# FFN activation transpose: staging buffers moved into the hi/lo slots, and explicit queue ordering of the transposing DMAs and their copies

A Trainium2 kernel in Tile, reviewed for correctness before it was run.

## The reference

~~~python
import math
import jax, jax.numpy as jnp
from jax import lax
import numpy as np
D_MODEL = 1024
BATCH = 1
SEQ = 256
DEPTH = 2
GRID_W = 64
NA_HEADS = 8
NA_HEAD_DIM = 64
NA_WIN_ROWS = 8
NA_WIN_COLS = 16
NA_QCOL_BLOCK = NA_WIN_COLS
NA_KCOL_BLOCK = 2 * NA_WIN_COLS
SW_HEADS = 8
SW_KV_HEADS = 2
SW_HEAD_DIM = 64
SW_WINDOW = 128
SW_BLOCK = 128
REL_BUCKETS = 32
REL_MAX_DIST = 128
D_FF = 2816
N_BRANCHES = 2
EPS = 1e-6
NEG = -1e30
NA_WIDTH = NA_HEADS * NA_HEAD_DIM
SW_Q_WIDTH = SW_HEADS * SW_HEAD_DIM
SW_KV_WIDTH = SW_KV_HEADS * SW_HEAD_DIM
IN_WIDTH = 3 * NA_WIDTH + SW_Q_WIDTH + 2 * SW_KV_WIDTH + N_BRANCHES * D_MODEL
kernel_name = "hybrid_natten_swa_macaron_encoder"
def rms_norm(x, g):
    xf = x.astype(jnp.float32)
    y = xf * lax.rsqrt(jnp.mean(xf * xf, axis=-1, keepdims=True) + EPS)
    return (y * g.astype(jnp.float32)).astype(x.dtype)
def swiglu(x, w_gate, w_up, w_down):
    return (jax.nn.silu(x @ w_gate) * (x @ w_up)) @ w_down
def t5_bucket(rel):
    nb = REL_BUCKETS // 2
    max_exact = nb // 2
    n = np.abs(rel)
    large = max_exact + (np.log(np.maximum(n, 1) / max_exact)
                         / np.log(REL_MAX_DIST / max_exact) * (nb - max_exact)).astype(np.int32)
    large = np.minimum(large, nb - 1)
    return ((rel > 0) * nb + np.where(n < max_exact, n, large)).astype(np.int32)
def neighbourhood_attention(q, k, v, rpb):
    B, S, H, dh = q.shape
    rows = S // GRID_W
    kr = min(NA_WIN_ROWS, rows)
    ncb = GRID_W // NA_QCOL_BLOCK
    r = np.arange(rows)
    row_start = np.clip(r - kr // 2, 0, rows - kr)
    key_rows = row_start[:, None] + np.arange(kr)
    cb = np.arange(ncb)
    kcol_start = np.clip(cb * NA_QCOL_BLOCK - NA_WIN_COLS // 2, 0, GRID_W - NA_KCOL_BLOCK)
    key_cols = kcol_start[:, None] + np.arange(NA_KCOL_BLOCK)
    key_idx = (key_rows[:, None, :, None] * GRID_W + key_cols[None, :, None, :])
    key_idx = key_idx.reshape(rows, ncb, kr * NA_KCOL_BLOCK)
    kg = k[:, key_idx]
    vg = v[:, key_idx]
    qb = q.reshape(B, rows, ncb, NA_QCOL_BLOCK, H, dh)
    s = jnp.einsum('brcqhd,brckhd->bhrcqk', qb, kg).astype(jnp.float32) / math.sqrt(dh)
    q_cols = cb[:, None] * NA_QCOL_BLOCK + np.arange(NA_QCOL_BLOCK)
    q_col_start = np.clip(q_cols - NA_WIN_COLS // 2, 0, GRID_W - NA_WIN_COLS)
    kc = key_cols[:, None, :]
    col_ok = (kc >= q_col_start[..., None]) & (kc < q_col_start[..., None] + NA_WIN_COLS)
    row_idx = key_rows - r[:, None] + NA_WIN_ROWS - 1
    col_idx = np.clip(kc - q_cols[..., None] + NA_WIN_COLS - 1, 0, 2 * NA_WIN_COLS - 2)
    bias = rpb[:, row_idx[:, None, None, :, None], col_idx[None, :, :, None, :]]
    bias = bias.reshape(H, rows, ncb, NA_QCOL_BLOCK, kr * NA_KCOL_BLOCK)
    mask = np.broadcast_to(col_ok[None, :, :, None, :],
                           (rows, ncb, NA_QCOL_BLOCK, kr, NA_KCOL_BLOCK))
    mask = mask.reshape(rows, ncb, NA_QCOL_BLOCK, kr * NA_KCOL_BLOCK)
    s = jnp.where(mask, s + bias.astype(jnp.float32), NEG)
    p = jax.nn.softmax(s, axis=-1)
    o = jnp.einsum('bhrcqk,brckhd->brcqhd', p.astype(v.dtype), vg)
    return o.reshape(B, S, H * dh)
def sliding_window_gqa(q, k, v, rel_bias, sink):
    B, S, _, dh = q.shape
    nb = S // SW_BLOCK
    rep = SW_HEADS // SW_KV_HEADS
    qb = q.reshape(B, nb, SW_BLOCK, SW_KV_HEADS, rep, dh)
    pad = ((0, 0), (SW_BLOCK, SW_BLOCK), (0, 0), (0, 0))
    kp = jnp.pad(k, pad).reshape(B, nb + 2, SW_BLOCK, SW_KV_HEADS, dh)
    vp = jnp.pad(v, pad).reshape(B, nb + 2, SW_BLOCK, SW_KV_HEADS, dh)
    kb = jnp.concatenate([kp[:, :-2], kp[:, 1:-1], kp[:, 2:]], axis=2)
    vb = jnp.concatenate([vp[:, :-2], vp[:, 1:-1], vp[:, 2:]], axis=2)
    s = jnp.einsum('bnqgrd,bnkgd->bgrnqk', qb, kb).astype(jnp.float32) / math.sqrt(dh)
    a = np.arange(SW_BLOCK)[:, None]
    j = np.arange(3 * SW_BLOCK)[None, :]
    rel = j - SW_BLOCK - a
    kpos = (np.arange(nb)[:, None, None] - 1) * SW_BLOCK + j[None]
    mask = (np.abs(rel)[None] <= SW_WINDOW) & (kpos >= 0) & (kpos < S)
    bias = rel_bias.astype(jnp.float32).reshape(SW_KV_HEADS, rep, 1, SW_BLOCK, 3 * SW_BLOCK)
    s = jnp.where(mask, s + bias, NEG)
    sink_b = sink.astype(jnp.float32).reshape(SW_KV_HEADS, rep, 1, 1, 1)
    m = jnp.maximum(s.max(axis=-1, keepdims=True), sink_b)
    e = jnp.exp(s - m)
    p = e / (e.sum(axis=-1, keepdims=True) + jnp.exp(sink_b - m))
    o = jnp.einsum('bgrnqk,bnkgd->bnqgrd', p.astype(v.dtype), vb)
    return o.reshape(B, S, SW_HEADS * dh)
def setup_inputs(seed: int = 0) -> dict:
    key = jax.random.key(seed)
    ks = jax.random.split(key, 24)
    L, D, F = DEPTH, D_MODEL, D_FF
    nrm = lambda k, shape, fan: jax.random.normal(k, shape, jnp.float32) * fan ** -0.5
    gain = lambda k, shape: 1.0 + 0.05 * jax.random.normal(k, shape, jnp.float32)
    return {
        "x": jax.random.normal(ks[0], (BATCH, SEQ, D), jnp.float32),
        "ffn1_norm": gain(ks[1], (L, D)),
        "ffn1_w_gate": nrm(ks[2], (L, D, F), D),
        "ffn1_w_up": nrm(ks[3], (L, D, F), D),
        "ffn1_w_down": nrm(ks[4], (L, F, D), F),
        "mix_norm": gain(ks[5], (L, D)),
        "w_in": nrm(ks[6], (L, D, IN_WIDTH), D),
        "b_gate": 0.01 * jax.random.normal(ks[7], (L, N_BRANCHES * D), jnp.float32),
        "na_q_norm": gain(ks[8], (L, NA_HEAD_DIM)),
        "na_k_norm": gain(ks[9], (L, NA_HEAD_DIM)),
        "na_rpb": 0.1 * jax.random.normal(ks[10], (L, NA_HEADS, 2 * NA_WIN_ROWS - 1, 2 * NA_WIN_COLS - 1), jnp.float32),
        "sw_q_norm": gain(ks[11], (L, SW_HEAD_DIM)),
        "sw_k_norm": gain(ks[12], (L, SW_HEAD_DIM)),
        "sw_sink": 0.5 * jax.random.normal(ks[13], (L, SW_HEADS), jnp.float32),
        "t5_rel_table": 0.1 * jax.random.normal(ks[14], (REL_BUCKETS, SW_HEADS), jnp.float32),
        "w_branch_na": nrm(ks[15], (L, NA_WIDTH, D), NA_WIDTH),
        "w_branch_sw": nrm(ks[16], (L, SW_Q_WIDTH, D), SW_Q_WIDTH),
        "w_out": nrm(ks[17], (L, D, D), D),
        "ffn2_norm": gain(ks[18], (L, D)),
        "ffn2_w_gate": nrm(ks[19], (L, D, F), D),
        "ffn2_w_up": nrm(ks[20], (L, D, F), D),
        "ffn2_w_down": nrm(ks[21], (L, F, D), F),
    }
def reference(x, ffn1_norm, ffn1_w_gate, ffn1_w_up, ffn1_w_down, mix_norm, w_in, b_gate,
              na_q_norm, na_k_norm, na_rpb, sw_q_norm, sw_k_norm, sw_sink, t5_rel_table,
              w_branch_na, w_branch_sw, w_out, ffn2_norm, ffn2_w_gate, ffn2_w_up, ffn2_w_down):
    B, S, D = x.shape
    rel = np.arange(3 * SW_BLOCK)[None, :] - SW_BLOCK - np.arange(SW_BLOCK)[:, None]
    t5_bias = jnp.transpose(t5_rel_table[t5_bucket(rel)], (2, 0, 1))
    splits = np.cumsum([NA_WIDTH, NA_WIDTH, NA_WIDTH, SW_Q_WIDTH, SW_KV_WIDTH, SW_KV_WIDTH])
    for l in range(DEPTH):
        x = x + 0.5 * swiglu(rms_norm(x, ffn1_norm[l]), ffn1_w_gate[l], ffn1_w_up[l], ffn1_w_down[l])
        h = rms_norm(x, mix_norm[l])
        z = h @ w_in[l]
        qa, ka, va, qs, ks_, vs, zg = jnp.split(z, splits, axis=-1)
        qa = rms_norm(qa.reshape(B, S, NA_HEADS, NA_HEAD_DIM), na_q_norm[l])
        ka = rms_norm(ka.reshape(B, S, NA_HEADS, NA_HEAD_DIM), na_k_norm[l])
        va = va.reshape(B, S, NA_HEADS, NA_HEAD_DIM)
        o_na = neighbourhood_attention(qa, ka, va, na_rpb[l])
        qs = rms_norm(qs.reshape(B, S, SW_HEADS, SW_HEAD_DIM), sw_q_norm[l])
        ks_ = rms_norm(ks_.reshape(B, S, SW_KV_HEADS, SW_HEAD_DIM), sw_k_norm[l])
        vs = vs.reshape(B, S, SW_KV_HEADS, SW_HEAD_DIM)
        o_sw = sliding_window_gqa(qs, ks_, vs, t5_bias, sw_sink[l])
        g = jax.nn.sigmoid((zg + b_gate[l]).astype(jnp.float32)).astype(x.dtype)
        g = g.reshape(B, S, N_BRANCHES, D)
        merged = g[:, :, 0] * (o_na @ w_branch_na[l]) + g[:, :, 1] * (o_sw @ w_branch_sw[l])
        x = x + merged @ w_out[l]
        x = x + 0.5 * swiglu(rms_norm(x, ffn2_norm[l]), ffn2_w_gate[l], ffn2_w_up[l], ffn2_w_down[l])
    return x
_drawn_inputs = setup_inputs
def setup_inputs(seed=0):
    import zlib
    import numpy as np
    out = dict(_drawn_inputs(seed))
    spreads = {}
    factors = {'mix_norm': 3.535,
     'b_gate': 8.0,
     'na_q_norm': 7.693,
     'na_k_norm': 7.227,
     'na_rpb': 4.069,
     'sw_q_norm': 8.0,
     'sw_k_norm': 8.0,
     'sw_sink': 8.0,
     't5_rel_table': 6.912}
    for name, (base, spread) in spreads.items():
        noise = np.random.default_rng([zlib.crc32(name.encode()), seed]).standard_normal(out[name].shape)
        drawn = base * np.exp(spread * noise) if base else spread * noise
        out[name] = __import__('jax').numpy.asarray(drawn.astype(out[name].dtype))
    for name, factor in factors.items():
        out[name] = (out[name] * factor).astype(out[name].dtype)
    return out
~~~

## The kernel before

This version passed the check below.

~~~python
import math
from contextlib import ExitStack
import numpy as np
import concourse.bass as bass
import concourse.tile as tile
from concourse import mybir
from concourse.masks import make_identity
from concourse._compat import with_exitstack
F32 = mybir.dt.float32
F32R = mybir.dt.float32r
I32 = mybir.dt.int32
BF16 = mybir.dt.bfloat16
U16 = mybir.dt.uint16
AF = mybir.ActivationFunctionType
ALU = mybir.AluOpType
AX = mybir.AxisListType
PSUM = bass.MemoryType.PSUM
DRAM = bass.MemoryType.DRAM
P = 128
D = 1024
S = 256
L = 2
FF = 2816
T = S // P
KD = D // P
FC = 256
NFC = FF // FC
NH = 8
DH = 64
GW = 64
ROWS = S // GW
NRC = 31
NRR = 15
HB = NRR * NRC
T2W = 5 * NRC + GW
EPS = 1e-6
NEG = -1e30
RING = 6
RAW = 4
LAG = 3
NORM_LAG, QK_LAG, P_LAG, V_LAG, M_LAG = 4.0, 16, 10, 7.5, 5.5
MORE = {"Q1": 2, ("sw", 4): 1.5, ("na", 4): 2, ("na", 5): 1.5}
ORDER = ("Q0 Q1 K0 K1 q1 q0 a5 k0 a5 k1 a3 v0 a1 a5 v1 a3 g0 a1 a5 g1 a4 g2 a0 g3 a0 a4 g4 a1 a5 g5 a4 "
         "g6 a0 g7")
FMAX = 3.0e38
IN_W = 4352
HEAD = 128
PLAN = "SFGFGGFGGSS"
PREP = {3: 1, 5: 3, 7: 6}
PREP_FIRST = {5: 1, 7: 3, 8: 6}
NS = sum(kind != "S" for kind in PLAN)
@with_exitstack
def hybrid_encoder(ctx, tc, x, w_gu1, w_d1, w_in, b_gate, qk_gain, rpb, sink, t5,
                   w_bna, w_bsw, w_out, w_gu2, w_d2, c_mask, c_band, out):
    nc = tc.nc
    const = ctx.enter_context(tc.tile_pool(name="const", bufs=1))
    ring = ctx.enter_context(tc.tile_pool(name="ring", bufs=1))
    act = ctx.enter_context(tc.tile_pool(name="act", bufs=1))
    small = ctx.enter_context(tc.tile_pool(name="small", bufs=4))
    ps_g = ctx.enter_context(tc.tile_pool(name="ps_g", bufs=2, space=PSUM))
    ps_acc = ctx.enter_context(tc.tile_pool(name="ps_acc", bufs=1, space=PSUM))
    ps_tp = ctx.enter_context(tc.tile_pool(name="ps_tp", bufs=2, space=PSUM))
    dram = ctx.enter_context(tc.tile_pool(name="dram", bufs=1, space=DRAM))
    def pad(pool, name, nbytes):
        nc.vector.memset(pool.tile([P, nbytes // 4], F32, name=name, tag=name, bufs=1), 0.0)
    wide = act.tile([P, HEAD + D], F32, name="x0", tag="x0")
    gain = wide[:, :3 * L * KD].rearrange("p (n k) -> p n k", n=3 * L)
    xs = [wide[:, HEAD:], act.tile([P, D], F32, name="x1", tag="x1")]
    def fetch(t, h):
        if (t, h) == (0, 0):
            nc.sync.dma_start(wide[:, :HEAD + 512], x[:P, :HEAD + 512])
        else:
            nc.sync.dma_start(xs[t][:, h * 512:(h + 1) * 512],
                              x[t * P:(t + 1) * P, HEAD + h * 512:HEAD + (h + 1) * 512])
    fetch(0, 0)
    ident = const.tile([P, P], F32, name="ident")
    make_identity(nc, ident)
    ident_r = const.tile([P, P], F32R, name="ident_r")
    nc.vector.tensor_copy(ident_r, ident)
    mhalf = const.tile([P, 8], F32, name="mhalf")
    nc.vector.memset(mhalf, -0.5)
    warm = const.tile([P, 1], F32, name="warm")
    warmed = nc.scalar.activation(warm, ident[:, :1], AF.Silu)
    qkg = const.tile([P, L, 4], F32, name="qkg")
    mask = const.tile([P, GW], F32, name="mask")
    snk = const.tile([P, L * NH], F32, name="snk")
    nsnk = const.tile([P, L * NH], F32, name="nsnk")
    def constants():
        with tc.issue_after(rstd_done[0].ins):
            nc.gpsimd.dma_start(qkg, qk_gain)
            nc.gpsimd.dma_start(mask, c_mask)
            nc.gpsimd.dma_start(snk, bass.AP(tensor=sink.tensor, offset=sink.offset, ap=[[0, P], [1, L * NH]]))
    def scaled():
        for g in (0, 2):
            nc.vector.scalar_tensor_tensor(qkg[:, :, g + 1], qkg[:, :, g + 1], 1.0 / math.sqrt(DH), qkg[:, :, g],
                                           op0=ALU.mult, op1=ALU.mult)
        nc.vector.tensor_scalar(nsnk, snk, -1.0, None, op0=ALU.mult)
    pad(const, "pad_c", 416)
    blank = ring.tile([P, 2, 512], F32R, name="blank", tag="wl", bufs=RING)
    nc.vector.memset(blank[:, 0, :].bitcast(F32), 0.0)
    idle = ps_acc.tile([P, 512], F32, name="idle", tag="po")
    def warmup(n):
        for _ in range(n):
            nc.tensor.matmul(idle, blank[:, 0, :P], blank[:, 0, :], start=True, stop=True)
    chain = {}
    def linked(engine, emit):
        with ExitStack() as order:
            if engine in chain:
                order.enter_context(tc.issue_after(chain[engine].ins))
            inst = emit()
        if chain:
            chain[engine] = inst
        return inst
    def parts(r, nk=2, n=512):
        wh = ring.tile([P, 2, 512], F32R, name="wh", tag="wh", bufs=RING)
        wl = ring.tile([P, 2, 512], F32R, name="wl", tag="wl", bufs=RING)
        split_to(wh[:, :nk, :n], wl[:, :nk, :n], r)
        return wh, wl
    def load(src, nk, n):
        raw = ring.tile([P, 2, 512], F32, name="raw", tag="raw", bufs=RAW)
        r = raw[:, :nk, :n]
        nc.sync.dma_start(r, src)
        return parts(r, nk, n)
    def columns(w, l, c0, n, nk=KD):
        return [load(w[l, 2 * i * P:(2 * i + 2) * P, c0:c0 + n].rearrange("(k p) n -> p k n", p=P), 2, n)
                for i in range(nk // 2)]
    def rows(w, l, k):
        return load(w[l, k * P:(k + 1) * P, :].rearrange("p (h n) -> p h n", h=2), 2, 512)
    now = [0.0]
    later = []
    def defer(lag, key, fn):
        later.append((now[0] + lag, len(later), key, fn))
        later.sort(key=lambda e: e[0])
    def need(*keys):
        for e in [e for e in later if e[2] in keys]:
            later.remove(e)
            e[3]()
    def tick(cost):
        now[0] += cost
        while later and later[0][0] <= now[0]:
            later.pop(0)[3]()
    def three(ps, xh, xl, wh, wl, first, last):
        nc.tensor.matmul(ps, xh, wh, start=first, stop=False)
        nc.tensor.matmul(ps, xh, wl, start=False, stop=False)
        nc.tensor.matmul(ps, xl, wh, start=False, stop=last)
    def rsqrt(v, n):
        y = small.tile([P, 8], F32, name="rs_y", tag="rs_y")[:, :n]
        rstd_done[0] = nc.gpsimd.tensor_tensor(y, v, mhalf[:, :n], ALU.pow)
        return y
    def flipped(ap):
        step, n = ap.ap[-1]
        return bass.AP(tensor=ap.tensor, offset=ap.offset + step * (n - 1), ap=[*ap.ap[:-1], [-step, n]])
    last_hi = [None]
    def split_to(hi, lo, src):
        last_hi[0] = linked("act", lambda: nc.scalar.activation(hi, src, AF.Copy))
        linked("dve", lambda: nc.vector.tensor_tensor(lo, src, hi.bitcast(F32), ALU.subtract))
    rstd_done = [None]
    xT = [None] * T
    rstd = [None] * T
    ssq = [None] * T
    def norm(t, n, half, apart=False):
        if half == 0:
            xT[t] = [act.tile([P, KD, P], F32R, name=f"x{p}{t}", tag=f"x{p}{t}") for p in "hl"]
            ssq[t] = small.tile([P, 2], F32, name="ssq", tag="ssq")
        ks = slice(4 * half, 4 * half + 4)
        tp = ps_tp.tile([P, 4, P], F32, name="tp", tag="tp")
        for i in range(4):
            k = 4 * half + i
            nc.tensor.transpose(tp[:, i, :], xs[t][:, k * P:(k + 1) * P], ident)
        xg = act.tile([P, 4, P], F32, name="xg", tag="xg", bufs=2)
        if apart and half == 1:
            for i in range(4):
                linked("act", lambda: nc.scalar.activation(xg[:, i, :], tp[:, i, :], AF.Copy,
                                                           scale=gain[:, n, 4 + i:5 + i]))
        else:
            linked("dve", lambda: nc.vector.tensor_tensor(
                xg, tp, gain[:, n, ks].unsqueeze(2).to_broadcast([P, 4, P]), ALU.mult))
        split_to(*(x[:, ks, :] for x in xT[t]), xg)
        if not apart:
            square(t, half)
    def square(t, half, junk=None):
        if junk is None:
            junk = act.tile([P, 512], BF16, name="junk", tag="xg", bufs=2)
        linked("act", lambda: nc.scalar.activation(junk, xs[t][:, half * 512:(half + 1) * 512], AF.Square,
                                                   accum_out=ssq[t][:, half:half + 1]))
        if half == 1:
            v = small.tile([P, 1], F32, name="ms", tag="ms")
            nc.vector.tensor_tensor(v, ssq[t][:, :1], ssq[t][:, 1:], ALU.add)
            nc.vector.tensor_scalar(v, v, 1.0 / D, EPS, op0=ALU.mult, op1=ALU.add)
            rstd[t] = rsqrt(v, 1)
    def opening(w, l, early):
        def piece(i, c=0):
            return load(w[l, 2 * i * P:(2 * i + 2) * P, c * 512:(c + 1) * 512].rearrange("(k p) n -> p k n", p=P),
                        2, 512)
        ps = [ps_g.tile([P, 512], F32, name="g", tag="g") for _ in range(T)]
        def steps(t, i):
            wh, wl = pieces[i]
            xh, xl = xT[t]
            for a, b in ((xh, wh), (xl, wh), (xh, wl)):
                for k in (2 * i, 2 * i + 1):
                    nc.tensor.matmul(ps[t], a[:, k, :], b[:, k % 2, :], start=a is xh and b is wh and k == 0,
                                     stop=b is wl and k == KD - 1)
            tick(2)
        pieces = []
        chain["act"] = warmed
        warmup(5)
        norm(0, 0, 0, True)
        pieces.append(piece(0))
        warmup(5)
        fetch(1, 0)
        norm(1, 0, 0, True)
        pieces.append(piece(1))
        fetch(0, 1)
        fetch(1, 1)
        warmup(3)
        steps(0, 0)
        norm(0, 0, 1, True)
        steps(1, 0)
        pieces.append(piece(2))
        norm(1, 0, 1, True)
        pieces.append(piece(3))
        square(0, 0, idle)
        square(0, 1, idle)
        for i in (1, 2, 3):
            for t in range(T):
                steps(t, i)
        second = [piece(0, 1)]
        square(1, 0, idle)
        early(ps[0])
        second.append(piece(1, 1))
        square(1, 1, idle)
        second += [piece(i, 1) for i in range(2, KD // 2)]
        chain.clear()
        defer(24, "constants", constants)
        defer(70, "scaled", scaled)
        return ps, second
    def project(t, pieces, n):
        ps = ps_g.tile([P, 512], F32, name="g", tag="g")
        for k in range(KD):
            need(("norm", t, k // 4))
            xh, xl = xT[t]
            wh, wl = pieces[k // 2]
            three(ps[:, :n], xh[:, k, :], xl[:, k, :], wh[:, k % 2, :n], wl[:, k % 2, :n], k == 0, k == KD - 1)
            tick(n / 512)
        return ps
    ACC = ((("pt", 1), ("po", 1)), (("sc", 2), ("sc", 2)))
    def out_bank(t, d):
        tag, n = ACC[t][d]
        return ps_acc.tile([P, 512], F32, name="acc", tag=tag, bufs=n)
    def out_rows(get, acc, k0, k1, last, w, l, scale, after, rest=None, split=None):
        pieces = [(k, *rows(w, l, k)) for k in range(k0, k1)]
        if split:
            split()
        for t in range(T):
            for d in range(2):
                for k, wh, wl in pieces:
                    first = acc[t][d] is None
                    if first:
                        acc[t][d] = out_bank(t, d)
                    xh, xl = get(t, k)
                    three(acc[t][d], xh, xl, wh[:, d, :], wl[:, d, :], first, last and k == k1 - 1)
                    tick(1)
                if last:
                    xd = xs[t][:, d * 512:(d + 1) * 512]
                    updated = nc.vector.scalar_tensor_tensor(xd, acc[t][d], scale, xd, op0=ALU.mult, op1=ALU.add)
                    if rest and t + d == 0:
                        with tc.issue_after(updated.ins):
                            rest()
                    after(t, d)
    def ffn(l, n, w_gu, w_d, after):
        with tc.tile_pool(name="ffn", bufs=1) as fp:
            hs = {}
            SLOT = ((1, 2), (0, 3))
            on_way = []
            def send(c, hh):
                z = act.tile([P, 2, 4 * P], U16, name="z16", tag="xg", bufs=2)
                nc.scalar.activation(z, hh.bitcast(U16).rearrange("p s (n two) -> p two (s n)", two=2), AF.Copy)
                zT = fp.tile([P, 2 * 4, P], U16, name="zT", tag="zT")
                nc.sync.dma_start_transpose(zT, z.rearrange("p two n -> p (two n)"))
                on_way.append((c, zT))
            def arrive():
                c, zT = on_way.pop(0)
                m = 4 if PLAN[c] == "S" else 7
                hi = fp.tile([P, m, P], F32R, name=f"hi{m}", tag=f"hi{m}", bufs=NS if m == 7 else NFC - NS)
                lo = fp.tile([P, m, P], F32R, name=f"lo{m}", tag=f"lo{m}", bufs=NS if m == 7 else NFC - NS)
                a = fp.tile([P, 8, P], F32, name="a", tag="sums", bufs=2)
                with tc.issue_after(last_hi[0].ins):
                    nc.scalar.activation(a[:, :4, :].bitcast(U16).rearrange("p s (n two) -> p two (s n)", two=2),
                                         zT.rearrange("p (two s) n -> p two (s n)", two=2), AF.Copy)
                if m == 7:
                    for to, x, y, op in ((4, 0, 3, ALU.add), (6, 1, 0, ALU.subtract), (5, 4, 1, ALU.subtract),
                                         (7, 2, 5, ALU.subtract)):
                        nc.vector.tensor_tensor(a[:, to, :], a[:, x, :], a[:, y, :], op)
                    split_to(hi, lo, a[:, 1:, :])
                else:
                    split_to(hi, lo, a[:, :4, :])
                hs[c] = (hi, lo)
            def get(t, k):
                return [h[:, SLOT[t][k % 2], :] for h in hs[k // 2]]
            stored = {}
            def block_row(k, c0=0, n=2):
                r = ring.tile([P, 2, 512], F32, name="raw", tag="raw", bufs=RAW)[:, :n, :]
                nc.sync.dma_start(r, w_d[l, k * P:(k + 1) * P, :n * 512].rearrange("p (h n) -> p h n", h=n))
                return r
            def differences(r0, r1, into):
                sub = lambda to, x, y: nc.vector.tensor_tensor(to, x, y, ALU.subtract)
                u = fp.tile([P, 2, 512], F32, name="u", tag="sums", bufs=2)
                sub(u[:, 0, :], r1[:, 1, :], r0[:, 1, :])
                sub(u[:, 1, :], r0[:, 1, :], r0[:, 0, :])
                us = into("u", u)
                v = fp.tile([P, 2, 512], F32, name="v", tag="sums", bufs=2)
                sub(v[:, 0, :], r1[:, 1, :], u[:, 1, :])
                sub(v[:, 1, :], r1[:, 0, :], v[:, 0, :])
                return us, into("v", v)
            def prepare(c):
                def into(name, r):
                    hl = [fp.tile([P, 2, 512], F32R, name=f"{name}{p}{c}", tag=f"{name}{p}{c}") for p in "hl"]
                    split_to(*hl, r)
                    return hl
                stored[c] = differences(block_row(2 * c), block_row(2 * c + 1), into)
            def sevens(c):
                r0 = block_row(2 * c, n=1 if c in stored else 2)
                r1 = block_row(2 * c + 1)
                place = ("xh0", "xl0", "xh1", "xl1")[(c - PLAN[:c].count("S")) % 4]
                both = act.tile([P, 2, 512], F32R, name="corner", tag=place)
                corner = [both[:, i, :] for i in range(2)]
                split_to(*corner, r0[:, 0, :])
                low = parts(r1)
                us, vs = stored.get(c) or differences(r0, r1, lambda name, r: parts(r))
                if on_way and c >= 2:
                    arrive()
                half = lambda pair, i: [p[:, i, :] for p in pair]
                return (("1", 0, corner), ("2", 1, half(low, 0)), ("3", 6, half(low, 1)), ("5", 3, half(us, 1)),
                        ("6", 4, half(vs, 0)), ("4", 2, half(vs, 1)), ("7", 5, half(us, 0)))
            def down():
                acc = [[None] * 2 for _ in range(T)]
                banks = {"2": (0, 0), "3": (0, 1), "4": (1, 0)}
                extra, rest = {}, []
                c = 0
                while c < NFC:
                    if PLAN[c] == "S":
                        end = NFC if "S" * (NFC - c) == PLAN[c:] else c + 1
                        out_rows(get, acc, 2 * c, 2 * end, end == NFC, w_d, l, 0.5, after, *rest,
                                 split=None if c else arrive)
                        c = end
                        continue
                    final = c == max(PLAN.rindex("F"), PLAN.rindex("G"))
                    for name, slot, (wh, wl) in sevens(c):
                        if name in banks:
                            t, d = banks[name]
                            first = acc[t][d] is None
                            if first:
                                acc[t][d] = out_bank(t, d)
                            bank = acc[t][d]
                        else:
                            first = name not in extra
                            if first:
                                pool, tag = (ps_g, "g") if name in "16" else (ps_tp, "tp")
                                extra[name] = pool.tile([P, 512], F32, name=tag, tag=tag)
                            bank = extra[name]
                        three(bank, *[h[:, slot, :] for h in hs[c]], wh, wl, first, final and name in extra)
                        tick(1)
                    if final:
                        rest.append(combine(extra))
                    c += 1
            def combine(acc):
                p1, p16 = [fp.tile([P, 2, 512], F32, name=n, tag="sums", bufs=2) for n in ("p1", "p16")]
                ends = act.tile([P, 512], F32, name="ends", tag="xg", bufs=2)
                nc.scalar.activation(p1[:, 0, :], acc["1"], AF.Copy, scale=0.5)
                def plus(to, name, x):
                    nc.vector.scalar_tensor_tensor(to, acc[name], 0.5, x, op0=ALU.mult, op1=ALU.add)
                    return to
                def add(t, d, u):
                    xd = xs[t][:, d * 512:(d + 1) * 512]
                    nc.vector.tensor_tensor(xd, xd, u, ALU.add)
                plus(xs[0][:, :512], "1", xs[0][:, :512])
                u2 = plus(p1[:, 1, :], "6", p1[:, 0, :])
                u3 = plus(p16[:, 0, :], "7", u2)
                u4 = plus(p16[:, 1, :], "5", u2)
                add(0, 1, u4)
                def rest():
                    plus(ends, "5", u3)
                    add(1, 0, u3)
                    add(1, 1, ends)
                return rest
            def glu(t, ps, pair):
                if t == 0:
                    pair[0] = act.tile([P, 4, P], F32, name="hh", tag="xg", bufs=2)
                h = pair[0][:, 0::3, :] if t else pair[0][:, 1:3, :]
                gate, up = (ps[:, i * FC:(i + 1) * FC].rearrange("p (i n) -> p i n", i=2) for i in range(2))
                linked("act", lambda: nc.scalar.activation(h, gate, AF.Silu, scale=rstd[t]))
                linked("dve", lambda: nc.vector.scalar_tensor_tensor(h, up, rstd[t], h, op0=ALU.mult, op1=ALU.mult))
            for c in range(NFC):
                first = n == 0 and c == 0
                pair = [None]
                if first:
                    both, second = opening(w_gu, l, lambda ps: glu(0, ps, pair))
                elif n == 0 and c == 1:
                    pieces = second
                else:
                    pieces = columns(w_gu, l, c * 512, 512)
                if c >= 2:
                    arrive()
                prep = PREP if n else PREP_FIRST
                if c in prep:
                    prepare(prep[c])
                for t in range(T):
                    if not first:
                        glu(t, project(t, pieces, 512), pair)
                    elif t:
                        glu(t, both[t], pair)
                send(c, pair[0])
            down()
    vec_d = dram.tile([NH, 511], F32, name="vec_d")
    def relative():
        vec = act.tile([P, 512], F32, name="vec", tag="xg", bufs=2)[:NH, :511]
        table = small.tile([NH, 32], F32, name="table", tag="table", bufs=1)
        with tc.issue_after(rstd_done[0].ins):
            nc.gpsimd.dma_start(vec, c_band)
            nc.gpsimd.dma_start(table, t5)
        for a, n, b, step in _runs(_t5_constants()[0]):
            src = table[:, b:b + 1].to_broadcast([NH, n]) if step == 0 else table[:, min(b, b + step * (n - 1)):][:, :n]
            if step < 0:
                src = flipped(src)
            nc.gpsimd.tensor_tensor(vec[:, a:a + n], vec[:, a:a + n], src, ALU.add)
        nc.gpsimd.dma_start(vec_d, vec)
    def mix(l, n, after):
        with tc.tile_pool(name="mix", bufs=1) as mp:
            def normed(ps, t, nh, dst):
                w = nh * DH
                z = mp.tile([P, 512], F32, name="z", tag="z", bufs=3)[:, :w]
                nc.scalar.activation(z, ps[:, :w], AF.Copy, scale=rstd[t])
                sq = act.tile([P, 512], F32, name="sq", tag="xg", bufs=2)[:, :w]
                nc.scalar.activation(sq, z, AF.Square)
                v = small.tile([P, 8], F32, name="hv", tag="hv")[:, :nh]
                nc.vector.tensor_reduce(v, sq.rearrange("p (h d) -> p h d", h=nh), AX.X, ALU.add)
                nc.vector.tensor_scalar(v, v, 1.0 / DH, EPS, op0=ALU.mult, op1=ALU.add)
                r = rsqrt(v, nh)
                nc.vector.tensor_tensor(dst, z.rearrange("p (h d) -> p h d", h=nh),
                                        r.unsqueeze(2).to_broadcast([P, nh, DH]), ALU.mult)
            def queries(key, ps, t, qT):
                qn = act.tile([P, NH, DH], F32, name="qn", tag="xg", bufs=2)
                normed(ps, t, NH, qn)
                qs = mp.tile([P, NH, 2, DH], F32R, name="qs", tag="qk", bufs=2)
                split_to(qs[:, :, 0, :], qs[:, :, 1, :], qn)
                def turn():
                    for half in range(2):
                        tp = ps_tp.tile([P, 4, P], F32R, name="tp", tag="tp")
                        for j in range(4):
                            nc.tensor.transpose(tp[:, j, :], qs[:, 4 * half + j].rearrange("p two d -> p (two d)"),
                                                ident_r)
                        nc.scalar.activation(qT[:, 4 * half:4 * half + 4, t * P:(t + 1) * P], flipped(tp), AF.Copy)
                defer(QK_LAG + MORE.get(key, 0), key, turn)
            def keys(key, ps, t, nh, g, kh, kl):
                kn = mp.tile([P, NH, 2, DH], F32, name="kn", tag="qk", bufs=2)
                normed(ps, t, nh, kn[:, :nh, 0, :])
                nc.gpsimd.tensor_copy(kn[:, :nh, 1, :], kn[:, :nh, 0, :])
                gk = qkg[:, l, g:g + 1]
                def turn():
                    for h0 in range(0, nh, 4):
                        m = min(4, nh - h0)
                        tp = ps_tp.tile([P, 4, P], F32, name="tp", tag="tp")
                        for j in range(m):
                            nc.tensor.transpose(tp[:, j, :], kn[:, h0 + j].rearrange("p two d -> p (two d)"), ident)
                        hi = kh[:, h0:h0 + m, t * P:(t + 1) * P]
                        nc.scalar.activation(hi, tp[:, :m, :], AF.Copy, scale=gk)
                        nc.vector.scalar_tensor_tensor(kl[:, h0:h0 + m, t * P:(t + 1) * P], tp[:, :m, :], gk,
                                                       hi.bitcast(F32), op0=ALU.mult, op1=ALU.subtract)
                defer(QK_LAG, key, turn)
            def values(hi, lo, ps, t):
                nc.scalar.activation(hi, ps, AF.Copy, scale=rstd[t])
                nc.vector.scalar_tensor_tensor(lo, ps, rstd[t], hi.bitcast(F32), op0=ALU.mult, op1=ALU.subtract)
            def attend(name, ins, qT, kh, kl, kidx, bias_of, vcol, ready, oT, sink_l=None):
                oh, ol = oT
                po = [None, None]
                with tc.issue_after(rstd_done[0].ins):
                    bias = [bias_of(0), bias_of(1)]
                def urgent(fn):
                    def run(*args):
                        with tc.high_priority(500):
                            fn(*args)
                    return run
                @urgent
                def front(h):
                    need(*ins)
                    if h + 2 < NH:
                        bias.append(bias_of(h + 2))
                    b = bias.pop(0)
                    least = FMAX
                    if sink_l is not None:
                        sk, least = (v[:, sink_l * NH + h:sink_l * NH + h + 1] for v in (snk, nsnk))
                    ps = ps_acc.tile([P, T, S], F32, name="sc", tag="sc", bufs=2)
                    S_ = mp.tile([P, T, S], F32, name="S", tag="S", bufs=LAG)
                    mx = small.tile([P, T], F32, name="mx", tag="mx")
                    sm = small.tile([P, T], F32, name="sm", tag="sm")
                    for t in range(T):
                        for i, k in enumerate((kh, kl)):
                            nc.tensor.matmul(ps[:, t, :], qT[:, h, t * P:(t + 1) * P], k[:, kidx(h), :],
                                             start=i == 0, stop=i == 1)
                    for t in range(T):
                        nc.vector.tensor_tensor_reduce(S_[:, t, :], ps[:, t, :], b(t), -1.0, least,
                                                       ALU.add, ALU.min, mx[:, t:t + 1])
                    for t in range(T):
                        nc.scalar.activation(S_[:, t, :], S_[:, t, :], AF.Exp, bias=mx[:, t:t + 1], scale=-1.0,
                                             accum_out=sm[:, t:t + 1])
                    if sink_l is not None:
                        es = small.tile([P, T], F32, name="es", tag="es")
                        nc.scalar.activation(es, mx, AF.Exp, bias=sk)
                        nc.vector.tensor_tensor(sm, sm, es, ALU.add)
                    nc.vector.reciprocal(sm, sm)
                    nc.gpsimd.tensor_tensor(S_, S_, sm.unsqueeze(2).to_broadcast([P, T, S]), ALU.mult)
                    defer(P_LAG + MORE.get((name, h), 0), (name, h, 0), lambda: turn(h, S_))
                @urgent
                def turn(h, S_):
                    tp = ps_acc.tile([P, T, T, P], F32, name="pt", tag="pt")
                    for t in range(T):
                        for kt in range(T):
                            nc.tensor.transpose(tp[:, kt, t, :], S_[:, t, kt * P:(kt + 1) * P], ident)
                    ph = mp.tile([P, T, T, P], F32R, name="ph", tag="ph", bufs=2)
                    pl = mp.tile([P, T, T, P], F32R, name="pl", tag="pl", bufs=2)
                    split_to(ph, pl, tp)
                    defer(V_LAG, (name, h, 1), lambda: back(h, ph, pl))
                @urgent
                def back(h, ph, pl):
                    assert ready()
                    if h % 2 == 0:
                        po[0] = ps_acc.tile([P, 2, T, P], F32, name="po", tag="po")
                        po[1] = mp.tile([P, T, P], F32, name="o", tag="o", bufs=2)
                    for kt in range(T):
                        for i, p in enumerate((ph, pl)):
                            nc.tensor.matmul(po[0][:, h % 2], vcol(kt, h), p[:, kt], start=kt + i == 0,
                                             stop=kt + i == 2)
                    a, b = (0, DH) if h % 2 == 0 else (DH, 0)
                    o, ov = po[1], flipped(po[0][:, h % 2])
                    nc.scalar.activation(o[a:a + DH], ov[b:b + DH], AF.Copy)
                    nc.vector.tensor_tensor(o[a:a + DH], o[a:a + DH], ov[a:a + DH], ALU.add)
                    if h % 2:
                        split_to(oh[:, h // 2], ol[:, h // 2], o)
                for h in range(NH):
                    yield lambda h=h: front(h)
            def pair(name, tag, shape):
                both = mp.tile([P, 2, *shape], F32R, name=name, tag=tag)
                return both[:, 0], both[:, 1]
            sqT = mp.tile([P, NH, S], F32R, name="sqT", tag="sq")
            skT = pair("skT", "sk", [2, S])
            sv = mp.tile([P, T, 2, 3 * DH], F32R, name="sv")
            qT = mp.tile([P, NH, S], F32R, name="qT")
            kT = (mp.tile([P, NH, S], F32R, name="kh", tag="kh"), mp.tile([P, NH, S], F32R, name="kl"))
            va = mp.tile([P, T, NH, P], F32R, name="va")
            oB = pair("oB", "oB", [4, T, P])
            oA = pair("oA", "sq", [4, T, P])
            gate = [mp.tile([P, T, 2, 512], F32, name=f"gate{br}") for br in range(2)]
            chunk = {}
            def unit(c0, n, t):
                if c0 not in chunk:
                    chunk[c0] = columns(w_in, l, c0, n)
                return project(t, chunk[c0], n)
            def sw_kv(t):
                ps = unit(2048, 256, t)
                keys(f"K{t}", ps, t, 2, 3, *skT)
                v = ps[:, P:2 * P].rearrange("p (h d) -> p h d", h=2)
                values(sv[:, t, :, :DH], sv[:, t, :, DH:2 * DH], v, t)
                nc.gpsimd.tensor_copy(sv[:, t, :, 2 * DH:], sv[:, t, :, :DH])
            def na_v(t):
                v = unit(1024, 512, t).rearrange("p (j e d) -> p j e d", j=4, e=2)
                w = va[:, t].rearrange("p (j e) (c d) -> p j e c d", e=2, c=2)
                for e in range(2):
                    values(w[:, :, e, e, :], w[:, :, e, 1 - e, :], v[:, :, e, :], t)
            def gates(t, c):
                bb = mp.tile([P, 512], F32, name="bb", tag="bb")
                nc.sync.dma_start(bb, bass.AP(tensor=b_gate.tensor, offset=b_gate.offset + (l * 4 + c) * 512,
                                              ap=[[0, P], [1, 512]]))
                g = gate[c // 2][:, t, c % 2, :]
                nc.vector.scalar_tensor_tensor(g, unit(2304 + c * 512, 512, t), rstd[t], bb, op0=ALU.mult, op1=ALU.add)
                nc.scalar.activation(g, g, AF.Tanh, scale=0.5)
            def sw_bias(h):
                b = mp.tile([P, 384], F32, name="t5b", tag="t5b", bufs=2)
                nc.sync.dma_start(b, bass.AP(tensor=vec_d.tensor, offset=vec_d.offset + h * 511, ap=[[1, P], [1, 384]]))
                return lambda t: b[:, P - t * P:P - t * P + S]
            def na_bias(h):
                t2 = mp.tile([P, T2W], F32, name="t2", tag="t2", bufs=2)
                for r in range(2):
                    nc.sync.dma_start(
                        t2[r * GW:(r + 1) * GW],
                        bass.AP(tensor=rpb.tensor,
                                offset=rpb.offset + (l * NH + h) * HB + (4 + r) * NRC + 15 - (GW - 1),
                                ap=[[1, GW], [1, T2W]]))
                b = mp.tile([P, T, ROWS, GW], F32, name="b", tag="b", bufs=2)
                base = t2[:, :]
                src = bass.AP(tensor=base.tensor, offset=base.offset + 2 * NRC,
                              ap=[base.ap[0], [-2 * NRC, T], [NRC, ROWS], [1, GW]])
                nc.gpsimd.tensor_tensor(b, src, mask[:, None, None, :].to_broadcast([P, T, ROWS, GW]), ALU.add)
                return lambda t: b[:, t].rearrange("p r c -> p (r c)")
            sw = attend("sw", ("Q0", "Q1", "K0", "K1"), sqT, *skT, lambda h: h // 4, sw_bias,
                        lambda kt, h: sv[:, kt, h // 4, h % 2 * DH:h % 2 * DH + P], lambda: True, oB, sink_l=l)
            na = attend("na", ("q0", "q1", "k0", "k1"), qT, *kT, lambda h: h, na_bias,
                        lambda kt, h: va[:, kt, h, :], lambda: "v1" in done, oA)
            step = {
                "Q": lambda t: queries(f"Q{t}", unit(1536, 512, t), t, sqT),
                "K": sw_kv,
                "q": lambda t: queries(f"q{t}", unit(0, 512, t), t, qT),
                "k": lambda t: keys(f"k{t}", unit(512, 512, t), t, NH, 1, *kT),
                "v": na_v,
                "g": lambda i: gates(i % 2, i // 2),
            }
            done = set()
            heads = iter([*[(sw, h) for h in range(NH)], *[(na, h) for h in range(NH)]])
            due = 0
            for token in ORDER.split():
                if token[0] == "a":
                    it, h = next(heads)
                    due = max(due, now[0] + int(token[1:]))
                    defer(due - now[0], ("front", it is na, h), next(it))
                else:
                    step[token[0]](int(token[1:]))
                    done.add(token)
            need(*[("front", True, h) for h in range(NH)])
            def branch(br, acc, t, pieces, ks):
                oh, ol = (oA, oB)[br]
                for k in ks:
                    wh, wl = pieces[k // 2]
                    for stage in range(2):
                        need((("na", "sw")[br], 2 * k, stage), (("na", "sw")[br], 2 * k + 1, stage))
                    three(acc, oh[:, k, t, :], ol[:, k, t, :], wh[:, k % 2, :], wl[:, k % 2, :], k == 0, k == 3)
                    tick(1)
            def gated(br, acc, t, d):
                g = gate[br][:, t, d, :]
                nc.vector.scalar_tensor_tensor(g, g, 1.0, acc, op0=ALU.add, op1=ALU.mult)
            def local(d):
                pieces = columns(w_bsw, l, d * 512, 512, 4)
                for t in range(T):
                    acc = ps_g.tile([P, 512], F32, name="g", tag="g")
                    branch(1, acc, t, pieces, range(4))
                    gated(1, acc, t, d)
            mT = [[act.tile([P, KD, P], F32R, name=f"x{p}{t}", tag=f"x{p}{t}") for p in "hl"] for t in range(T)]
            def merge(t, d):
                tp = ps_tp.tile([P, 4, P], F32, name="tp", tag="tp")
                for j in range(4):
                    nc.tensor.transpose(tp[:, j, :], gate[0][:, t, d, j * P:(j + 1) * P], ident)
                split_to(*(m[:, 4 * d:4 * d + 4, :] for m in mT[t]), tp)
            def grid(d):
                pieces = columns(w_bna, l, d * 512, 512, 4)
                acc = [ps_acc.tile([P, 512], F32, name="br", tag="sc", bufs=2) for _ in range(T)]
                for ks in ((0, 1, 2), (3,)):
                    for t in range(T):
                        branch(0, acc[t], t, pieces, ks)
                for t in range(T):
                    gated(0, acc[t], t, d)
                    g = gate[0][:, t, d, :]
                    nc.vector.tensor_tensor(g, g, gate[1][:, t, d, :], ALU.add)
                    defer(M_LAG, ("merge", t, d), lambda t=t: merge(t, d))
            for d in range(2):
                local(d)
                grid(d)
            def get(t, k):
                need(("merge", t, k // 4))
                return [m[:, k, :] for m in mT[t]]
            acc = [[None] * 2 for _ in range(T)]
            for k in (0, 4):
                out_rows(get, acc, k, k + 4, k == 4, w_out, l, 0.5, after)
    def store(t, d):
        cols = slice(d * 512, (d + 1) * 512)
        nc.sync.dma_start(out[t * P:(t + 1) * P, cols], xs[t][:, cols])
    def soon(n):
        return lambda t, d: defer(NORM_LAG - ((n, t, d) == (3, 1, 0)), ("norm", t, d), lambda: norm(t, n, d))
    defer(180, "relative", relative)
    for l in range(L):
        ffn(l, 3 * l, w_gu1, w_d1, soon(3 * l + 1))
        mix(l, 3 * l + 1, soon(3 * l + 2))
        ffn(l, 3 * l + 2, w_gu2, w_d2, soon(3 * l + 3) if l + 1 < L else store)
def _t5_constants():
    rel = np.arange(-255, 256)
    nb, exact = 16, 8
    n = np.abs(rel)
    large = exact + (np.log(np.maximum(n, 1) / exact) / np.log(128 / exact) * (nb - exact)).astype(np.int32)
    bucket = (rel > 0) * nb + np.where(n < exact, n, np.minimum(large, nb - 1))
    band = np.where(n <= 128, 0.0, NEG).astype(np.float32)
    return [int(b) for b in bucket], np.ascontiguousarray(np.broadcast_to(band, (NH, 511)))
def _runs(bucket):
    runs, a = [], 0
    while a < len(bucket):
        step = bucket[a + 1] - bucket[a] if a + 1 < len(bucket) else 0
        step = step if abs(step) == 1 and a + 2 < len(bucket) and bucket[a + 2] - bucket[a + 1] == step else 0
        n = 1
        while a + n < len(bucket) and bucket[a + n] - bucket[a + n - 1] == step:
            n += 1
        runs.append((a, n, bucket[a], step))
        a += n
    return runs
def _window_constant():
    q = np.arange(GW)[:, None]
    k = np.arange(GW)[None, :]
    start = np.clip(q - 8, 0, GW - 16)
    m = np.where((k >= start) & (k < start + 16), 0.0, NEG).astype(np.float32)
    return np.ascontiguousarray(np.concatenate([m, m], 0)[::-1])
def kernel(**inputs):
    import concourse.bacc as _bacc
    from concourse.bass_utils import run_bass_kernel_spmd as _run
    a = {k: np.ascontiguousarray(v) for k, v in inputs.items()}
    def gate_up(g, u):
        return np.ascontiguousarray(
            np.stack([g.reshape(L, D, NFC, FC), u.reshape(L, D, NFC, FC)], axis=3)).reshape(L, D, 2 * FF)
    norms = np.stack([a["ffn1_norm"], a["mix_norm"], a["ffn2_norm"]], axis=1).reshape(3 * L, KD, P)
    qk = np.stack([a["na_q_norm"], a["na_k_norm"], a["sw_q_norm"], a["sw_k_norm"]], axis=2)
    band = _t5_constants()[1]
    x_in = np.zeros((S, HEAD + D), np.float32)
    x_in[:, HEAD:] = a["x"].reshape(S, D)
    x_in[:P, :3 * L * KD] = norms.transpose(2, 0, 1).reshape(P, 3 * L * KD)
    arrays = {
        "x": x_in,
        "w_gu1": gate_up(a["ffn1_w_gate"], a["ffn1_w_up"]),
        "w_d1": a["ffn1_w_down"],
        "w_in": a["w_in"],
        "b_gate": a["b_gate"],
        "qk_gain": np.ascontiguousarray(np.concatenate([qk, qk], axis=1).transpose(1, 0, 2)),
        "rpb": a["na_rpb"],
        "sink": a["sw_sink"],
        "t5": np.ascontiguousarray(a["t5_rel_table"].T),
        "w_bna": a["w_branch_na"],
        "w_bsw": a["w_branch_sw"],
        "w_out": a["w_out"],
        "w_gu2": gate_up(a["ffn2_w_gate"], a["ffn2_w_up"]),
        "w_d2": a["ffn2_w_down"],
        "c_mask": _window_constant(),
        "c_band": band,
    }
    nc = _bacc.Bacc("TRN2", target_bir_lowering=False, num_devices=1, dynamic_dma_scratch_size=2048)
    feeds, args = {}, []
    for name, v in arrays.items():
        feeds[f"in_{name}"] = v
        args.append(nc.dram_tensor(f"in_{name}", v.shape, mybir.dt.from_np(v.dtype), kind="ExternalInput").ap())
    args.append(nc.dram_tensor("out_0", (S, D), F32, kind="ExternalOutput").ap())
    with tile.TileContext(nc, schedule_with_timeline_sim=True) as tc:
        with tc.manual_schedule(engines={mybir.EngineType.PE}):
            hybrid_encoder(tc, *args)
    r = _run(nc, [feeds], core_ids=[0])
    return r.results[0]["out_0"].reshape(1, S, D)
~~~

## The change

The two 16-bit staging tiles of the FFN activation transpose no longer take an `xg` slot and a separate `zT` buffer. They borrow slots of the `hi`/`lo` tags that the finished chunk will occupy later, which frees SBUF and relieves `xg`. Scheduling edges place each transposing DMA behind the second weight load of the chunk three trips later, and place each joining copy behind the next chunk's splitting copy on ScalarE. `columns` now takes the piece indices, so the edge can be attached between pieces.

~~~diff
--- before.py
+++ after.py
@@ -115,16 +115,20 @@
         wh = ring.tile([P, 2, 512], F32R, name="wh", tag="wh", bufs=RING)
         wl = ring.tile([P, 2, 512], F32R, name="wl", tag="wl", bufs=RING)
         split_to(wh[:, :nk, :n], wl[:, :nk, :n], r)
         return wh, wl
+    last_load = [None]
     def load(src, nk, n):
         raw = ring.tile([P, 2, 512], F32, name="raw", tag="raw", bufs=RAW)
         r = raw[:, :nk, :n]
-        nc.sync.dma_start(r, src)
+        last_load[0] = nc.sync.dma_start(r, src)
         return parts(r, nk, n)
-    def columns(w, l, c0, n, nk=KD):
+    def behind(inst, other):
+        tc.add_manual_dep(inst.ins, other.ins.name,
+                          mybir.DependencyInfo(mybir.DependencyClass.NoSync, mybir.DependencyReason.DATA))
+    def columns(w, l, c0, n, ks=range(KD // 2)):
         return [load(w[l, 2 * i * P:(2 * i + 2) * P, c0:c0 + n].rearrange("(k p) n -> p k n", p=P), 2, n)
-                for i in range(nk // 2)]
+                for i in ks]
     def rows(w, l, k):
         return load(w[l, k * P:(k + 1) * P, :].rearrange("p (h n) -> p h n", h=2), 2, 512)
     now = [0.0]
     later = []
@@ -149,11 +153,10 @@
         return y
     def flipped(ap):
         step, n = ap.ap[-1]
         return bass.AP(tensor=ap.tensor, offset=ap.offset + step * (n - 1), ap=[*ap.ap[:-1], [-step, n]])
-    last_hi = [None]
     def split_to(hi, lo, src):
-        last_hi[0] = linked("act", lambda: nc.scalar.activation(hi, src, AF.Copy))
+        linked("act", lambda: nc.scalar.activation(hi, src, AF.Copy))
         linked("dve", lambda: nc.vector.tensor_tensor(lo, src, hi.bitcast(F32), ALU.subtract))
     rstd_done = [None]
     xT = [None] * T
     rstd = [None] * T
@@ -270,25 +273,30 @@
     def ffn(l, n, w_gu, w_d, after):
         with tc.tile_pool(name="ffn", bufs=1) as fp:
             hs = {}
             SLOT = ((1, 2), (0, 3))
-            on_way = []
+            on_way, sent, apart = [], {}, {}
+            def half(c, p, shape=None, dtype=F32R):
+                m, n = (4, NFC - NS) if PLAN[c] == "S" else (7, NS)
+                return fp.tile(shape or [P, m, P], dtype, name=p if shape else f"{p}{m}", tag=f"{p[:2]}{m}", bufs=n)
             def send(c, hh):
-                z = act.tile([P, 2, 4 * P], U16, name="z16", tag="xg", bufs=2)
-                nc.scalar.activation(z, hh.bitcast(U16).rearrange("p s (n two) -> p two (s n)", two=2), AF.Copy)
-                zT = fp.tile([P, 2 * 4, P], U16, name="zT", tag="zT")
-                nc.sync.dma_start_transpose(zT, z.rearrange("p two n -> p (two n)"))
+                m = 8 if PLAN[c] == "S" else 14
+                z = half(c, "lo16", [P, m, P], U16)[:, :8, :].rearrange("p s n -> p (s n)")
+                taken = nc.scalar.activation(z.rearrange("p (two n) -> p two n", two=2),
+                                             hh.bitcast(U16).rearrange("p s (n two) -> p two (s n)", two=2), AF.Copy)
+                zT = half(c, "hi16", [P, m, P], U16)[:, :8, :]
+                sent[c] = nc.sync.dma_start_transpose(zT, z)
+                apart[c] = taken
                 on_way.append((c, zT))
             def arrive():
                 c, zT = on_way.pop(0)
-                m = 4 if PLAN[c] == "S" else 7
-                hi = fp.tile([P, m, P], F32R, name=f"hi{m}", tag=f"hi{m}", bufs=NS if m == 7 else NFC - NS)
-                lo = fp.tile([P, m, P], F32R, name=f"lo{m}", tag=f"lo{m}", bufs=NS if m == 7 else NFC - NS)
                 a = fp.tile([P, 8, P], F32, name="a", tag="sums", bufs=2)
-                with tc.issue_after(last_hi[0].ins):
-                    nc.scalar.activation(a[:, :4, :].bitcast(U16).rearrange("p s (n two) -> p two (s n)", two=2),
-                                         zT.rearrange("p (two s) n -> p two (s n)", two=2), AF.Copy)
-                if m == 7:
+                joined = nc.scalar.activation(a[:, :4, :].bitcast(U16).rearrange("p s (n two) -> p two (s n)", two=2),
+                                              zT.rearrange("p (two s) n -> p two (s n)", two=2), AF.Copy)
+                if c + 1 < NFC:
+                    behind(joined, apart[c + 1])
+                hi, lo = half(c, "hi"), half(c, "lo")
+                if PLAN[c] != "S":
                     for to, x, y, op in ((4, 0, 3, ALU.add), (6, 1, 0, ALU.subtract), (5, 4, 1, ALU.subtract),
                                          (7, 2, 5, ALU.subtract)):
                         nc.vector.tensor_tensor(a[:, to, :], a[:, x, :], a[:, y, :], op)
                     split_to(hi, lo, a[:, 1:, :])
@@ -397,9 +405,13 @@
                     both, second = opening(w_gu, l, lambda ps: glu(0, ps, pair))
                 elif n == 0 and c == 1:
                     pieces = second
                 else:
-                    pieces = columns(w_gu, l, c * 512, 512)
+                    pieces = []
+                    for i in range(KD // 2):
+                        pieces += columns(w_gu, l, c * 512, 512, [i])
+                        if i == 1 and c - 3 in sent:
+                            behind(sent[c - 3], last_load[0])
                 if c >= 2:
                     arrive()
                 prep = PREP if n else PREP_FIRST
                 if c in prep:
@@ -626,9 +638,9 @@
             def gated(br, acc, t, d):
                 g = gate[br][:, t, d, :]
                 nc.vector.scalar_tensor_tensor(g, g, 1.0, acc, op0=ALU.add, op1=ALU.mult)
             def local(d):
-                pieces = columns(w_bsw, l, d * 512, 512, 4)
+                pieces = columns(w_bsw, l, d * 512, 512, range(2))
                 for t in range(T):
                     acc = ps_g.tile([P, 512], F32, name="g", tag="g")
                     branch(1, acc, t, pieces, range(4))
                     gated(1, acc, t, d)
@@ -638,9 +650,9 @@
                 for j in range(4):
                     nc.tensor.transpose(tp[:, j, :], gate[0][:, t, d, j * P:(j + 1) * P], ident)
                 split_to(*(m[:, 4 * d:4 * d + 4, :] for m in mT[t]), tp)
             def grid(d):
-                pieces = columns(w_bna, l, d * 512, 512, 4)
+                pieces = columns(w_bna, l, d * 512, 512, range(2))
                 acc = [ps_acc.tile([P, 512], F32, name="br", tag="sc", bufs=2) for _ in range(T)]
                 for ks in ((0, 1, 2), (3,)):
                     for t in range(T):
                         branch(0, acc[t], t, pieces, ks)
~~~

## The check

The check is the build for the chip, then a run in the instruction-level simulator with its race detector on. The run must end, and the outputs must be finite and agree with the reference within bounds. The ways it can end:

A. it passes
B. a data race: two accesses to the same memory (SBUF, PSUM or DRAM) that nothing orders, a PSUM bank conflict among them
C. a semaphore race: a wait that different increments can meet, or an increment or clear that is not ordered with a wait and can change what the wait sees
D. deadlock or hang: instructions wait on each other for ever, whether the build finds the cycle, the simulator stops, or the run times out
E. NaN or inf turns up in an output or on the way
F. wrong values: finite, but they differ from the reference by more than the check allows
G. a read of memory that was never written or still holds another tile's data, or an access out of bounds
H. the build refuses the kernel: no space, an operand or instruction that the hardware rules do not allow, or a check of the builder such as low-precision accumulation
I. the chip stops the program with an error

## The review, before the run

**Sizes and layout.** `PLAN` has 3 `S` and 8 other chunks, so `lo4`/`hi4` have 3 slots and `lo7`/`hi7` have 8. U16 `[P,14,P]` is 3584 bytes, the same as F32R `[P,7,P]`. `[P,8,P]` U16 is 2048 bytes, the same as `[P,4,P]`. `[:, :8, :]` keeps the free dimensions contiguous, so every rearrange merges. All 1024 elements are written by `taken`, transposed, and read by `joined`; the unused tail is never read. The Trainium skill's "DMA: Bandwidth & Descriptors" asks for 2-byte data and 32-byte alignment in SBUF. The slot sizes keep that alignment.

**Ordering of reuse.** `lo16` is written by ScalarE and read by the DMA. `hi16` is written by the DMA and read by `joined`. Both are tile objects, so a later `lo` or `hi` in the slot waits for their release, DMA completion included. The new edges are NoSync and same-queue (SP with SP, ScalarE with ScalarE), and no data ordering rests on them. Removing `last_hi` drops only a scheduling hint.

**Slot counts.** The `lo7` order is lo16(1), lo16(2), lo(1), lo16(3), lo(2), …, lo(6), lo16(8), lo(7), lo(8).
- At lo16(8), lo(1..6), lo16(7) and lo16(8) make 8.
- At hi(7), hi(1..6), hi16(8) and hi(7) make 8, since `joined` has already read hi16(7).
- In the `4` tags, chunk 0 plus two stagings make 3, and `joined` frees one before hi(9).

This fits exactly with slots taken from a free pool.

**Least trusted: the forward edge `behind(sent[c - 3], last_load[0])`.** It holds an earlier-traced DMA behind a later-traced load. First writes of a tag keep code order, so the consequences are:
- `joined(k)` follows load(k+3,1).
- hi(k) follows hi16(k+1), so it follows load(k+4,1). a(k) in `sums` is held until then.
- lo16(k) follows lo(k-2), so `taken(k)` follows load(k+2,1). hh(k) is held until then.

A cycle needs load(c,1) to wait on one of these.

*`raw`, 4 slots.* After a `prepare` in trip c-1, its two block rows wait for `u`. That waits for a(c-3), which comes behind load(c,1). The two rows plus (c,0) and (c,1) make 4, which fits.

*Worst case.* `PREP_FIRST` prepares in trips 7 and 8. v7 needs a(5) released, which is after load(9,1), because `v` also reads u7. So b1(7), b0(8) and b1(8) are all held. b0(7) is already free, because u7 can run after load(8,1). One slot remains: (9,0) is split and freed, then (9,1) takes it. That split needs the `wh`/`wl` slot of (7,2), which is freed by `project(1,7)`.

*PE progress.* `project(1,7)` needs both glus of chunk 6. hh(6) needs hh(4) freed by `taken(4)`, which follows load(6,1). No path returns to load(9,1).

*Other trips.* With `PREP` the preparations are two trips apart, so at most two block rows are held at load(c,1). load(10,1) has only b1(8) held. Chunks 8 to 10 have no forward edge. `down` calls `arrive` for 9 and 10 with free slots.

**ScalarE edge.** `joined(c)` comes behind `apart[c + 1]`, which exists when `arrive` runs, because `arrive` lags by two trips. Chunk 10 is excluded. `taken(c+1)` needs lo(c-1), not `joined(c)`, so there is no cycle.

**Python.** `half` inside `sevens` is a local shadow, while `arrive` sees the outer one. `local` and `grid` pass `range(2)`, matching `pieces[k // 2]` for k below 4. `add_manual_dep` is called without a reason string; a mandatory argument there would stop the build.

**Numerics.** The 16-bit halves go through the fp32 path and are exact, as before. Matmul order and PSUM banks are unchanged, and SBUF use falls.

Chances: A 77%, B 2%, C 1%, D 11%, E 1%, F 2%, G 1%, H 4%, I 1%.

Forecast: A

## The result

The version passed the check.

## An earlier try

An earlier version of this change deadlocked:

~~~text
DeadlockException: Deadlock detected!
Tile raw_1062 (needed by I-1063, InstDMACopy from kernel.py::123) is waiting for a slot of tag 'raw' (without tag= or offset=, a tile's tag is its name) of pool 'ring' (bufs=4); all of that tag's slots are held by raw_872, raw_874, raw_983, raw_985.
If the tiles on a line above must be live at the same time, raise bufs= for their tag or give some of them another tag.
  line 744, in kernel: with tile.TileContext(nc, schedule_with_timeline_sim=True) as tc:
~~~

From that version to this one:

~~~diff
--- before.py
+++ after.py
@@ -274,7 +274,7 @@
         with tc.tile_pool(name="ffn", bufs=1) as fp:
             hs = {}
             SLOT = ((1, 2), (0, 3))
-            on_way, sent, joined = [], {}, {}
+            on_way, sent, apart = [], {}, {}
             def half(c, p, shape=None, dtype=F32R):
                 m, n = (4, NFC - NS) if PLAN[c] == "S" else (7, NS)
                 return fp.tile(shape or [P, m, P], dtype, name=p if shape else f"{p}{m}", tag=f"{p[:2]}{m}", bufs=n)
@@ -285,14 +285,15 @@
                                              hh.bitcast(U16).rearrange("p s (n two) -> p two (s n)", two=2), AF.Copy)
                 zT = half(c, "hi16", [P, m, P], U16)[:, :8, :]
                 sent[c] = nc.sync.dma_start_transpose(zT, z)
-                if c - 1 in joined:
-                    behind(joined[c - 1], taken)
+                apart[c] = taken
+                on_way.append((c, zT))
+            def arrive():
+                c, zT = on_way.pop(0)
                 a = fp.tile([P, 8, P], F32, name="a", tag="sums", bufs=2)
-                joined[c] = nc.scalar.activation(a[:, :4, :].bitcast(U16).rearrange("p s (n two) -> p two (s n)", two=2),
-                                                 zT.rearrange("p (two s) n -> p two (s n)", two=2), AF.Copy)
-                on_way.append((c, a))
-            def arrive():
-                c, a = on_way.pop(0)
+                joined = nc.scalar.activation(a[:, :4, :].bitcast(U16).rearrange("p s (n two) -> p two (s n)", two=2),
+                                              zT.rearrange("p (two s) n -> p two (s n)", two=2), AF.Copy)
+                if c + 1 < NFC:
+                    behind(joined, apart[c + 1])
                 hi, lo = half(c, "hi"), half(c, "lo")
                 if PLAN[c] != "S":
                     for to, x, y, op in ((4, 0, 3, ALU.add), (6, 1, 0, ALU.subtract), (5, 4, 1, ALU.subtract),
~~~

## Why

**The tightest place: `raw`, with the edge `behind(sent[c - 3], last_load[0])`.** This edge puts a transposing DMA behind a load that is traced three trips later. Anything that waits for the DMA also waits for that load, so the load must not wait for any of it.

The earlier try shows the failure. By the hunk header, line 123 is the `dma_start` in `load`, so the waiter is a weight load. The trips can be counted if each tile and each instruction takes one number.
- Four loads make 24, two projections 50, `hh` and both `glu` calls 5.
- `send` makes 6 in that try and `arrive` 8. A plain trip is 93.
- `prepare` adds 18, so two trips in a row with `prepare` lie 111 apart, which is 983 − 872.
- Only `PREP_FIRST` prepares in neighbouring trips, 7 and 8. The holders are therefore the two block rows of trip 7 (raw_872, raw_874) and of trip 8 (raw_983, raw_985).
- After raw_985 come its DMA at 986, the rest of `prepare` to 1000, projections and `glu` to 1055, and `send` to 1061. raw_1062 is the first load of trip 9.

In code order the holders come first and the load of trip 9 last. That try wrote `a` in `send`, so the order in `sums` was a(5), a(6), then trip 7's `u`. a(6) comes from `sent[6]`, which is behind the second load of trip 9. `u` could not start, neither could trip 8's, and all four rows stayed held. The load that would let `sent[6]` go found no slot.

The passing version allocates `a` and issues `joined` in `arrive`, two trips later. The order is now a(5), `u`, `v` in trip 7 and a(6), `u`, `v` in trip 8.
- Of the transposing DMAs, trip 7's `u` waits for none later than `sent[5]`, which is behind the second load of trip 8. It runs, and its first row is freed.
- `v` reads `u`, so it needs the slot of a(5). a(5) is read into hi(5), which is written after hi16(6), so `v` waits for the second load of trip 9.
- Held at that point are one row from trip 7 and two from trip 8. The fourth slot serves the first load of trip 9, then the second.

The same edge `joined(c)` behind `taken(c+1)` stands in both versions. What moved is the point where `a` enters `sums` and `joined` is issued.

**The first load's split.** It needs a `wh`/`wl` slot, which `project(1, …)` of trip 7 gives up. That projection needs the `glu` calls of chunk 6. They need an `xg` slot from `taken(4)`, which goes back only to the second load of trip 6.

**Borrowed slots.** `lo16` is read by the DMA and `hi16` by `joined`. Both are tiles, so the later `lo` and `hi` wait for their release. Each tag is full but never over: six finished chunks plus two staging tiles make 8 in the `7` tags.

**Small slips (not run).** `RAW = 3` leaves no slot for trip 9's first load. With `sent[c - 4]`, trip 7's `u` would wait for the second load of trip 9, and four rows would be held again.

**Not settled.** No run of the changed code leaves out either edge, so the evidence does not show what they gain or how close other schedules come. The slot counts for `hi` and `lo` are read from the code; the pass agrees with them.

## On a chip

No run on a chip is shown, so its speed and its result there are open. The Trainium skill's "DMA: Bandwidth & Descriptors" warns that two transposing streams in flight together can corrupt each other silently; the code issues every transposing DMA from `nc.sync`, so that case does not arise here. That ScalarE copies the 16-bit halves bit for bit on the chip rests on nothing shown beyond the simulator's pass.

## The review in hindsight

The forecast was right. The deciding step was to treat the forward edge as the least trusted line and to count `raw` at its worst trips: "b0(7) is already free, because u7 can run after load(8,1). One slot remains". That is the difference between this version and the earlier try, where trip 7's `u` also had to wait for trip 9's load and all four rows stayed held.

The review also followed the load's own needs, the `wh`/`wl` slot and `project(1,7)`, and found no path back. That closed the other way to a cycle that it examined at these trips, and D at 11% was a fair remainder.

Its one doubt about the build, `add_manual_dep` without a reason string, is answered by the pass: the builder accepts the call.

## What to carry to other kernels

When a change holds an early instruction behind a later load, list everything that waits for the early one, through first-write order of each tag as well as through data. Then count the slots the later load needs while all of that is held, at the trips where extra users fall side by side. Where a tile is first written can matter as much as how many slots its tag has: the deadlock here went away with `RAW` and the `sums` slots unchanged, once `a` entered `sums` two trips later.
